# A change to a kernel

A Trainium2 kernel in Tile for eight cores. Each change is traced through the code before it is run; then its result is given, and at the end why.

## The inputs

From the reference program:

~~~python
D_MODEL = 1024
BATCH = 1
SEQ = 512
DEPTH = 1
DIFF_HEADS = 4
DIFF_HD = 64
DIFF_VD = 2 * DIFF_HD
DIFF_W = DIFF_HEADS * DIFF_VD
NSA_HEADS = 8
NSA_KV = 2
NSA_GQ = NSA_HEADS // NSA_KV
NSA_HD = 64
NSA_W = NSA_HEADS * NSA_HD
MIX_W = DIFF_W + NSA_W
CMP_LEN = 32
CMP_STRIDE = 16
CMP_HIDDEN = 256
SLC_BLOCK = 64
SLC_TOPK = 16
WINDOW = 512
Q_BLOCK = 128
SLC_Q_CHUNK = 64
N_BUCKETS = 32
MAX_DISTANCE = 128
N_BIAS_HEADS = DIFF_HEADS + NSA_HEADS
D_FF = -(-8 * D_MODEL // (3 * 256)) * 256
NSA_KV_W = NSA_KV * NSA_HD
N_IN = 3 * DIFF_HEADS * 2 * DIFF_HD + NSA_W + 6 * NSA_KV_W + 3 * NSA_HEADS
NEG = -1e30
EPS = 1e-6
kernel_name = "hymba_diff_nsa_block"
_drawn_inputs = setup_float32
def setup_float32(seed: int = 0) -> dict:
    key = jax.random.key(0)
    ks = jax.random.split(key, 24)
    f32 = jnp.float32
    nrm = lambda k, shape, s: (jax.random.normal(k, shape, f32) * s)
    gain = lambda k, shape: 1.0 + 0.05 * jax.random.normal(k, shape, f32)
    L = DEPTH
    return {
        "x": jax.random.normal(ks[0], (BATCH, SEQ, D_MODEL), f32),
        "norm1": gain(ks[1], (L, D_MODEL)),
        "w_in": nrm(ks[2], (L, D_MODEL, N_IN), D_MODEL ** -0.5),
        "lambda_q1": nrm(ks[3], (L, DIFF_HD), 0.1),
        "lambda_k1": nrm(ks[4], (L, DIFF_HD), 0.1),
        "lambda_q2": nrm(ks[5], (L, DIFF_HD), 0.1),
        "lambda_k2": nrm(ks[6], (L, DIFF_HD), 0.1),
        "diff_subln": gain(ks[7], (L, DIFF_VD)),
        "cmp_pos_k": nrm(ks[8], (L, CMP_LEN, NSA_HD), 0.5),
        "cmp_w1_k": nrm(ks[9], (L, CMP_LEN * NSA_HD, CMP_HIDDEN), (CMP_LEN * NSA_HD) ** -0.5),
        "cmp_w2_k": nrm(ks[10], (L, CMP_HIDDEN, NSA_HD), CMP_HIDDEN ** -0.5),
        "cmp_pos_v": nrm(ks[11], (L, CMP_LEN, NSA_HD), 0.5),
        "cmp_w1_v": nrm(ks[12], (L, CMP_LEN * NSA_HD, CMP_HIDDEN), (CMP_LEN * NSA_HD) ** -0.5),
        "cmp_w2_v": nrm(ks[13], (L, CMP_HIDDEN, NSA_HD), CMP_HIDDEN ** -0.5),
        "nsa_norm": gain(ks[14], (L, NSA_W)),
        "w_out": nrm(ks[15], (L, MIX_W, D_MODEL), MIX_W ** -0.5),
        "norm2": gain(ks[16], (L, D_MODEL)),
        "w_gate": nrm(ks[17], (L, D_MODEL, D_FF), D_MODEL ** -0.5),
        "w_up": nrm(ks[18], (L, D_MODEL, D_FF), D_MODEL ** -0.5),
        "w_down": nrm(ks[19], (L, D_FF, D_MODEL), D_FF ** -0.5),
        "rel_bias": nrm(ks[20], (N_BUCKETS, N_BIAS_HEADS), 0.5),
        "final_norm": gain(ks[21], (D_MODEL,)),
    }
def setup_float32(seed=0):
    import zlib
    import numpy as np
    out = dict(_drawn_inputs(seed))
    spreads = {}
    factors = {'lambda_q1': 4.361, 'lambda_k1': 3.167, 'lambda_q2': 8.0}
    for name, (base, spread) in spreads.items():
        noise = np.random.default_rng([zlib.crc32(name.encode()), seed]).standard_normal(out[name].shape)
        drawn = base * np.exp(spread * noise) if base else spread * noise
        out[name] = __import__('jax').numpy.asarray(drawn.astype(out[name].dtype))
    for name, factor in factors.items():
        out[name] = (out[name] * factor).astype(out[name].dtype)
    return out
def setup_inputs():
    return {k: jnp.asarray(v).astype(jnp.bfloat16) for k, v in setup_float32(0).items()}
~~~

## The kernel

This version passes the check below.

~~~python
import math
from contextlib import ExitStack
import ml_dtypes
import numpy as np
import concourse.bass as bass
from concourse.libnrt import PhysicalAddress, get_dma_mask_from_physical, logical_to_physical_core_id
from concourse.masks import make_identity
from concourse import mybir
AF = mybir.ActivationFunctionType
ALU = mybir.AluOpType
AX = mybir.AxisListType
BF = mybir.dt.bfloat16
F32 = mybir.dt.float32
C8 = ("core_a", "core_b", "hbm")
RG = [list(range(8))]
NEG = -1e30
EPS = 1e-6
def input_shard_spec():
    return {
        "cmp_w1_k": (None, None, C8),
        "cmp_w1_v": (None, None, C8),
        "w_gate": (None, None, C8),
        "w_up": (None, None, C8),
        "w_down": (None, C8, None),
    }
def _bucket(d):
    if d < 16:
        return d
    return min(31, 16 + int(math.log(d / 16) / math.log(8) * 16))
def _tables():
    eye = np.eye(128, dtype=np.float32)
    anti = eye[::-1].copy()
    t = np.arange(512).reshape(4, 128).T
    n = np.arange(32)
    ok = (n[None, None, :] * 16 + 31 <= t[:, :, None]) & (n < 31)
    cmask = np.where(ok, 0.0, NEG).astype(np.float32)
    has = (t >= 31).astype(np.float32)
    hot = np.zeros((128, 384), np.float32)
    for m in range(383):
        d = 255 - m
        if d < 0:
            hot[32, m] = NEG
        else:
            hot[_bucket(d), m] += 1.0
            hot[31, m] -= 1.0
    cst = np.concatenate([anti, cmask.reshape(128, 128), has], axis=1)
    selh = np.zeros((128, 2, 32), np.float32)
    selxh = np.zeros((128, 4, 2, 2, 32), np.float32)
    for p in range(16):
        for h in range(2):
            selh[p::16, h, h * 16 + p] = 1.0
            for hf in range(2):
                for b in range(4):
                    selxh[hf * 64 + b * 16 + p, b, hf, h, h * 16 + p] = 1.0
    selc = np.concatenate([selh.reshape(128, 64), selxh.reshape(128, 512)], axis=1)
    per = np.zeros((8, 128, 68), np.float32)
    for c in range(8):
        g = c // 4
        for d in range(64):
            per[c, g * 64 + d, d] = 1.0
        per[c, g * 64:(g + 1) * 64, 64] = 0.125
        per[c, :, 65] = 1.0 - (c % 2)
        per[c, :, 66] = -float(c % 2)
    i = np.arange(128)
    pair = np.concatenate([
        (i[:, None] % 64 == i[None, :64]),
        (i[:, None] % 16 == i[None, :] % 16),
        (i[:, None] % 64 == i[None, :] % 64) & (i[:, None] < 64),
        (i[:, None] % 64 == i[None, :] % 64),
    ], axis=1).astype(np.float32)
    b = ml_dtypes.bfloat16
    return hot[:33].astype(b), cst.astype(b), selc.astype(b), per.astype(b), pair
def kernel(tc, ins, outs):
    nc = tc.nc
    out = outs[0]
    hot_np, cst_np, selc_np, per_np, pair_np = _tables()
    hot_d = nc.inline_tensor(hot_np, name="c_hot")
    cst_d = nc.inline_tensor(cst_np, name="c_cst")
    selc_d = nc.inline_tensor(selc_np, name="c_selc")
    per_d = nc.inline_tensor(per_np, name="c_per")
    pair_d = nc.inline_tensor(pair_np, name="c_pair")
    PE, DVE, ACT, POOL, SP = nc.tensor, nc.vector, nc.scalar, nc.gpsimd, nc.sync
    with ExitStack() as es:
        sb = es.enter_context(tc.sbuf_pool(name="sb", bufs=1))
        wk = es.enter_context(tc.sbuf_pool(name="wk", bufs=3))
        pmm = es.enter_context(tc.psum_pool(name="pmm", bufs=4))
        ptp = es.enter_context(tc.psum_pool(name="ptp", bufs=2))
        po = es.enter_context(tc.psum_pool(name="po", bufs=2))
        dp = es.enter_context(tc.tile_pool(name="dr", bufs=1, space=bass.MemoryType.DRAM))
        kvT = sb.tile([128, 6, 512], BF, name="kvT")
        gall = sb.tile([64, 8, 64], BF, name="gall")
        dall = sb.tile([64, 8, 128], BF, name="dall")
        nall = sb.tile([64, 8, 64], BF, name="nall")
        hall = [sb.tile([128, 8, 4, 64], BF, name=f"hall{i}") for i in range(2)]
        rball = sb.tile([128, 8, 64], F32, name="rball")
        dr = [sb.tile([128, 1024], BF, name=f"drr{b}") for b in range(4)]
        yall = [dp.tile([128, 1024], BF, name=f"yall{b}") for b in range(4)]
        shared = [kvT, gall, dall, nall, hall[0], hall[1], rball, *dr, *yall]
        ces = ExitStack()
        cc = ces.enter_context(tc.collective(replica_groups=RG, shared_outs=[t[:] for t in shared], sems=len(shared)))
        sem_of = {id(t): cc.sems[i] for i, t in enumerate(shared)}
        total = {}
        def send(dst_tile, dst, src, done=True, **kw):
            key = id(dst_tile)
            inc = cc.remote_dma_broadcast_einops(dst, src, remote_sem=sem_of[key], **kw)
            total[key] = total.get(key, 0) + inc
            if done:
                cc.wait_inc(sem_of[key], total[key], acquire=[dst_tile[:]])
        es.enter_context(tc.manual_schedule())
        xt = sb.tile([128, 4, 1024], BF, name="xt")
        xv = ins["x"][0].rearrange("(b p) d -> p b d", p=128)
        grow = sb.tile([8, 128], BF, name="grow")
        hot = sb.tile([33, 384], BF, name="hot_t")
        tab = sb.tile([33, 2], BF, name="tab")
        DVE.memset(tab[:], 1.0)
        ident = sb.tile([128, 128], BF, name="ident")
        make_identity(nc, ident[:])
        nhalf = sb.tile([128, 64], F32, name="nhalf")
        DVE.memset(nhalf[:], -0.5)
        def filler(n, src, cols, pool=None):
            scr = ptp.tile([128, 512], F32, name="tp") if pool is None else pool.tile([128, 512], F32, name="mm")
            for _ in range(n):
                PE.matmul(scr[:, 0:cols], lhsT=ident[:], rhs=src[:, 0:cols], start=True, stop=True)
        ppid = POOL.partition_id()
        POOL.dma_start(out=tab[0:32, 0:1], in_=ins["rel_bias"][:, bass.ds(ppid + 4, 1)])
        POOL.dma_start(out=tab[0:32, 1:2], in_=ins["rel_bias"][:, bass.ds(ppid // 2, 1)])
        identf = sb.tile([128, 128], F32, name="identf")
        make_identity(nc, identf[:])
        lamv = sb.tile([64, 4], BF, name="lamv")
        for i, nm in enumerate(["lambda_q1", "lambda_k1", "lambda_q2", "lambda_k2"]):
            POOL.dma_start(out=lamv[:, i:i + 1], in_=ins[nm][0].rearrange("(p o) -> p o", o=1))
        SP.dma_start(out=xt[:, 0], in_=xv[:, 0])
        SP.dma_start(out=grow[:], in_=ins["norm1"][0].rearrange("(j p) -> j p", p=128))
        SP.dma_start(out=xt[:, 1], in_=xv[:, 1])
        SP.dma_start(out=hot[:], in_=hot_d[:, :])
        SP.dma_start(out=xt[:, 2], in_=xv[:, 2])
        SP.dma_start(out=xt[:, 3], in_=xv[:, 3])
        pid = SP.partition_id()
        w3 = ins["w_in"][0].rearrange("(a p) d -> p a d", p=128)
        wA = sb.tile([128, 8, 6, 16], BF, name="wA")
        srcA = w3[:, :, 2048:2816].rearrange("p a (u s) -> p a u s", u=6)[:, :, :, bass.ds(pid * 16, 16)]
        for u in range(6):
            SP.dma_start(out=wA[:, :, u], in_=srcA[:, :, u])
        per = sb.tile([128, 68], BF, name="per")
        SP.dma_start(out=per[:], in_=per_d[bass.ds(pid, 1), :, :].rearrange("o p c -> (o p) c"))
        wB = sb.tile([128, 8, 128], BF, name="wB")
        SP.dma_start(out=wB[:, :, 0:64], in_=w3[:, :, bass.ds(pid * 64, 64)])
        SP.dma_start(out=wB[:, :, 64:128], in_=w3[:, :, bass.ds(pid * 64 + 512, 64)])
        fs = sb.tile([2, 384], BF, name="fs")
        fd = dp.tile([2, 384], BF, name="fd")
        wV = sb.tile([128, 8, 131], BF, name="wV")
        wC = sb.tile([128, 8, 64], BF, name="wC")
        cst = sb.tile([128, 260], BF, name="cst")
        anti = cst[:, 0:128]
        cmask = cst[:, 128:256].rearrange("p (b n) -> p b n", b=4)
        hascmp = cst[:, 256:260]
        selc = sb.tile([128, 576], BF, name="selc")
        selh = selc[:, 0:64].rearrange("p (h m) -> p h m", h=2)
        selxh = selc[:, 64:576].rearrange("p (b f h m) -> p b f h m", b=4, f=2, h=2)
        selg = per[:, 0:64]
        def rsqrt(dst, ss, n, scale, cols):
            tmp = wk.tile([128, 8], F32, name="rs_tmp")
            DVE.tensor_scalar(tmp[0:n, 0:cols], ss, scale, EPS, op0=ALU.mult, op1=ALU.add)
            POOL.tensor_tensor(dst, tmp[0:n, 0:cols], nhalf[0:n, 0:cols], op=ALU.pow)
        hT = sb.tile([128, 8, 512], BF, name="hT")
        ss1 = sb.tile([128, 4], F32, name="ss1")
        rs1 = sb.tile([128, 4], F32, name="rs1")
        g1f = sb.tile([128, 8], F32, name="g1f")
        tps = [[pmm.tile([128, 4, 256], BF, name="mm") for _ in range(2)] for _ in range(2)]
        filler(10, ident, 128)
        for b in range(4):
            for j in range(8):
                PE.transpose(tps[b // 2][j // 4][:, j % 4, (b % 2) * 128:(b % 2) * 128 + 128],
                             xt[:, b, j * 128:(j + 1) * 128], ident[:])
            if b == 0:
                pgn = ptp.tile([128, 8], BF, name="tp")
                PE.transpose(pgn[:], grow[:], ident[0:8, 0:8])
                DVE.tensor_copy(g1f[:], pgn[:])
            if b == 1:
                filler(1, xt[:, 0], 512)
            junk = wk.tile([128, 1024], BF, name="junk")
            ACT.activation(junk[:], xt[:, b], AF.Square, accum_out=ss1[:, b:b + 1])
            if b % 2:
                for j in range(8):
                    DVE.tensor_scalar(hT[:, j, (b // 2) * 256:(b // 2) * 256 + 256], tps[b // 2][j // 4][:, j % 4],
                                      g1f[:, j:j + 1], None, op0=ALU.mult)
                    if j == 1:
                        rsqrt(rs1[:, b - 1:b + 1], ss1[:, b - 1:b + 1], 128, 1.0 / 1024, 2)
        pos = sb.tile([32, 2, 64], BF, name="pos")
        POOL.dma_start(out=pos[:, 0, :], in_=ins["cmp_pos_k"][0])
        POOL.dma_start(out=pos[:, 1, :], in_=ins["cmp_pos_v"][0])
        grow2 = sb.tile([13, 128], BF, name="grow2")
        gains = sb.tile([128, 13], F32, name="gains")
        POOL.dma_start(out=grow2[0:8], in_=ins["norm2"][0].rearrange("(j p) -> j p", p=128))
        POOL.dma_start(out=grow2[8:12], in_=ins["nsa_norm"][0].rearrange("(j p) -> j p", p=128))
        POOL.dma_start(out=grow2[12:13], in_=ins["diff_subln"][0:1, :])
        w2 = sb.tile([64, 8, 64], BF, name="w2")
        POOL.dma_start(out=w2[0:32], in_=ins["cmp_w2_k"][0].rearrange("(r p) d -> p r d", p=32))
        POOL.dma_start(out=w2[32:64], in_=ins["cmp_w2_v"][0].rearrange("(r p) d -> p r d", p=32))
        pF = ptp.tile([2, 384], F32, name="tp")
        PE.matmul(pF[:], lhsT=tab[:], rhs=hot[:], start=True, stop=True)
        ACT.copy(fs[:], pF[:])
        SP.dma_start(out=fd[:], in_=fs[:])
        SP.dma_start(out=wC[:], in_=w3[:, :, bass.ds(pid * 64 + 1536, 64)])
        SP.dma_start(out=wV[:, :, 0:128], in_=w3[:, :, bass.ds((pid // 2) * 128 + 1024, 128)])
        SP.dma_start(out=wV[:, :, 128:131], in_=w3[:, :, bass.ds(pid * 3 + 2816, 3)])
        SP.dma_start(out=cst[:], in_=cst_d[:, :])
        T3 = sb.tile([128, 2, 256], BF, name="T3")
        fa = fd[:]
        for i in (1, 0):
            SP.dma_start(out=T3[:, i, :],
                         in_=bass.AP(tensor=fa.tensor, offset=fa.offset + i * 384, ap=[[1, 128], [1, 256]]))
        w1 = sb.tile([128, 2, 16, 32], BF, name="w1")
        wo = sb.tile([128, 8, 1024], BF, name="wo")
        wos = ins["w_out"][0].rearrange("(j p) d -> p j d", p=128)
        wg = sb.tile([128, 8, 352], BF, name="wg")
        wgs = ins["w_gate"][0].rearrange("(j p) d -> p j d", p=128)
        wu = sb.tile([128, 8, 352], BF, name="wu")
        wus = ins["w_up"][0].rearrange("(j p) d -> p j d", p=128)
        wd = sb.tile([128, 3, 1024], BF, name="wd")
        wds = ins["w_down"][0, 0:256].rearrange("(k p) d -> p k d", p=128)
        xo = sb.tile([128, 512], BF, name="xo")
        pairm = sb.tile([128, 448], F32, name="pairm")
        gf = sb.tile([128, 128], BF, name="gf")
        big = [(wo[:, 2 * z:2 * z + 2], wos[:, 2 * z:2 * z + 2]) for z in range(4)]
        for z in range(2):
            big.append((wg[:, 4 * z:4 * z + 4], wgs[:, 4 * z:4 * z + 4]))
            big.append((wu[:, 4 * z:4 * z + 4], wus[:, 4 * z:4 * z + 4]))
        big += [(wd[:, 0], wds[:, 0]), (wd[:, 1], wds[:, 1]), (wd[0:96, 2], ins["w_down"][0, 256:352])]
        def prefetch(n=1):
            for _ in range(n):
                dst, src = big.pop(0)
                ix = (slice(0, 1),) + (0,) * (len(dst.shape) - 2) + (slice(0, 1),)
                DVE.memset(dst[ix], 0.0)
                SP.dma_start(out=dst, in_=src)
        def early_big(n):
            for _ in range(n):
                dst, src = big.pop(0)
                SP.dma_start(out=dst, in_=src)
        def late_small():
            xs = ins["x"][0].rearrange("(b s p) (h c) -> s h b p c", b=4, p=16, h=2)
            for h in range(2):
                SP.dma_start(out=xo[64 * h:64 * h + 64], in_=xs[bass.ds(pid, 1), h])
            SP.dma_start(out=pairm[:], in_=pair_d[:, :])
            SP.dma_start(out=selc[:], in_=selc_d[:, :])
            fn = ins["final_norm"]
            fn = fn[:] if not isinstance(fn, bass.AP) else fn
            SP.dma_start(out=gf[:], in_=bass.AP(tensor=fn.tensor, offset=fn.offset, ap=[[128, 8], [0, 16], [1, 128]]))
        perf = sb.tile([128, 4], F32, name="perf")
        filler(2, xt[:, 1], 512)
        pRB = ptp.tile([128, 512], F32, name="tp")
        for b in range(4):
            PE.matmul(pRB[:, b * 128:(b + 1) * 128], lhsT=rs1[:, b:b + 1].to_broadcast([128, 128]),
                      rhs=identf[:], start=True, stop=True)
        RB = sb.tile([128, 512], F32, name="RB")
        ACT.copy(RB[:], pRB[:])
        pA = pmm.tile([128, 512], F32, name="mm")
        for j in range(8):
            PE.matmul(pA[0:96], lhsT=wA[:, j].rearrange("p u s -> p (u s)"), rhs=hT[:, j, :],
                      start=(j == 0), stop=(j == 7))
        lj = sb.tile([64, 2], F32, name="lj")
        ones = sb.tile([64, 128], F32, name="ones")
        POOL.memset(ones[:], 1.0)
        ls = sb.tile([128, 4], F32, name="ls")
        coef = ls[:, 3:4]
        def lam_a():
            pl = ptp.tile([128, 2], F32, name="tp")
            PE.matmul(pl[:], lhsT=ones[:], rhs=lj[:], start=True, stop=True)
            ACT.activation(ls[:, 0:2], pl[:], AF.Exp)
        def lam_b():
            DVE.tensor_sub(ls[:, 2:3], ls[:, 0:1], ls[:, 1:2])
            DVE.tensor_scalar(ls[:, 2:3], ls[:, 2:3], 0.2, perf[:, 2:3], op0=ALU.add, op1=ALU.mult)
            DVE.tensor_add(ls[:, 3:4], ls[:, 2:3], perf[:, 1:2])
        gdf = sb.tile([128, 8], F32, name="gdf")
        DVE.tensor_mul(lj[:], lamv[:, 0::2], lamv[:, 1::2])
        DVE.tensor_copy(perf[:], per[:, 64:68])
        kvm = sb.tile([96, 512], BF, name="kvm")
        DVE.tensor_mul(kvm[:], pA[0:96], RB[0:96])
        send(kvT, kvT[:], kvm[:], repeat="R (u p) c -> S (R p) u c", sizes={"p": 16})
        DVE.memset(w1[0:1, 0, 0, 0:1], 0.0)
        SP.dma_start(out=w1[:, 0], in_=ins["cmp_w1_k"][0].rearrange("(j p) d -> p j d", p=128))
        SP.dma_start(out=w1[:, 1], in_=ins["cmp_w1_v"][0].rearrange("(j p) d -> p j d", p=128))
        early_big(2)
        pB = pmm.tile([128, 512], F32, name="mm")
        for j in range(8):
            PE.matmul(pB[:], lhsT=wB[:, j, :], rhs=hT[:, j, :], start=(j == 0), stop=(j == 7))
        dqT = sb.tile([64, 512], BF, name="dqT")
        dkT = sb.tile([64, 512], BF, name="dkT")
        DVE.scalar_tensor_tensor(dqT[:], pB[0:64], 0.125, RB[0:64], op0=ALU.mult, op1=ALU.mult)
        DVE.tensor_mul(dkT[:], pB[64:128], RB[64:128])
        rs1c = sb.tile([128, 4], F32, name="rs1c")
        vaug = sb.tile([128, 4, 129], BF, name="vaug")
        gates = sb.tile([128, 4, 3], F32, name="gates")
        DVE.memset(vaug[:, :, 128:129], 1.0)
        vn = sb.tile([128, 2, 4, 65], BF, name="vn")
        DVE.memset(vn[:, :, :, 64:65], 1.0)
        kcp = sb.tile([128, 2, 2, 272], BF, name="kcp")
        DVE.memset(kcp[:, :, :, 256:272], 0.0)
        def projV(z):
            pV = pmm.tile([128, 2, 131], F32, name="mm")
            for i in range(2):
                b = 2 * z + i
                for j in range(8):
                    PE.matmul(pV[:, i, :], lhsT=hT[:, j, b * 128:(b + 1) * 128], rhs=wV[:, j, :],
                              start=(j == 0), stop=(j == 7))
            for i in range(2):
                b = 2 * z + i
                ACT.activation(vaug[:, b, 0:128], pV[:, i, 0:128], AF.Copy, scale=rs1c[:, b:b + 1])
                DVE.tensor_scalar(gates[:, b, :], pV[:, i, 128:131], rs1[:, b:b + 1], None, op0=ALU.mult)
        nqT = sb.tile([128, 512], BF, name="nqT")
        pCs = []
        gh = sb.tile([128, 4], F32, name="gh")
        def gate_act():
            ACT.activation(gates[:], gates[:], AF.Tanh, scale=0.5)
            POOL.tensor_scalar(gates[:], gates[:], 0.5, 0.5, op0=ALU.mult, op1=ALU.add)
            POOL.tensor_mul(gh[:], gates[:, :, 0], hascmp)
        def projC(part):
            if part == 0:
                pCs.append(pmm.tile([128, 512], F32, name="mm"))
            pC = pCs[0]
            for j in range(4 * part, 4 * part + 4):
                for z in range(2):
                    PE.matmul(pC[64 * z:64 * z + 64], lhsT=wC[:, j, :], rhs=hT[:, j, :], start=(j == 0), stop=(j == 7))
            if part == 1:
                DVE.scalar_tensor_tensor(nqT[:], pC[:], perf[:, 0:1], RB[:], op0=ALU.mult, op1=ALU.mult)
        blocks = [("d", q) for q in range(4)] + [("s", q) for q in range(4)] + [("w", q) for q in (3, 2, 1, 0)]
        st = {}
        Od = [None, None]
        On = {}
        dout = sb.tile([128, 4, 128], BF, name="dout")
        acc = sb.tile([128, 4, 64], F32, name="acc")
        nout = sb.tile([128, 4, 64], BF, name="nout")
        def do_S(i):
            m, qi = blocks[i]
            qT, kT, ti = (dqT, dkT[:], 1) if m == "d" else (nqT, kvT[:, 2 if m == "s" else 4, :], 0)
            kl = (qi + 1) * 128
            S = pmm.tile([128, 512], F32, name="mm")
            PE.matmul(S[:, 0:kl], lhsT=qT[:, qi * 128:kl], rhs=kT[:, 0:kl], start=True, stop=False)
            lo = max(0, qi - 1) * 128
            w = kl - lo
            PE.matmul(S[:, lo:kl], lhsT=anti, rhs=T3[:, ti, 256 - w:256], start=False, stop=True)
            nm = wk.tile([128, 1], F32, name="nm")
            DVE.tensor_reduce(out=nm[:], in_=S[:, 0:kl], axis=AX.X, op=ALU.max, negate=True)
            st[i] = (S, nm)
        def do_exp(i):
            m, qi = blocks[i]
            kl = (qi + 1) * 128
            S, nm = st[i]
            P = wk.tile([128, 512], BF, name="P")
            ACT.activation(P[:, 0:kl], S[:, 0:kl], AF.Exp, bias=nm[:])
            st[i] = P
        def do_T(i):
            m, qi = blocks[i]
            kl = (qi + 1) * 128
            P = st[i]
            tp = ptp.tile([128, 512], BF, name="tp")
            for kj in range(qi + 1):
                PE.transpose(tp[:, kj * 128:(kj + 1) * 128], P[:, kj * 128:(kj + 1) * 128], ident[:])
            PT = wk.tile([128, 512], BF, name="PT")
            if (qi == 3 and m != "w") or i == len(blocks) - 1:
                DVE.tensor_copy(PT[:, 0:kl], tp[:, 0:kl])
            else:
                ACT.copy(PT[:, 0:kl], tp[:, 0:kl])
            st[i] = PT
        def do_PV(i):
            m, qi = blocks[i]
            PT = st.pop(i)
            if m == "d":
                if qi % 2 == 0:
                    Od[qi // 2] = po.tile([128, 2, 129], F32, name="O")
                O, V, vw = Od[qi // 2][:, qi % 2, :], vaug, 129
            else:
                if m == "w" and qi == 0:
                    m = "w0"
                if m not in On:
                    On[m] = po.tile([128, 4, 65], F32, name="O")
                O, V, vw = On[m][:, qi, :], vn[:, 0 if m == "s" else 1], 65
            for kj in range(qi + 1):
                PE.matmul(O, lhsT=PT[:, kj * 128:(kj + 1) * 128], rhs=V[:, kj, 0:vw],
                          start=(kj == 0), stop=(kj == qi))
        rcs = sb.tile([128, 4], F32, name="rcs")
        def slc_r():
            DVE.reciprocal(rcs[:], On["s"][:, :, 64])
        def slc_g():
            DVE.tensor_mul(rcs[:], rcs[:], gates[:, :, 1])
        def slc_out():
            DVE.tensor_mul(acc[:], On["s"][:, :, 0:64], rcs[:].unsqueeze(2).to_broadcast([128, 4, 64]))
        def win_out(qs):
            O = On["w0" if qs[0] == 0 else "w"]
            lo, hi = qs[0], qs[-1] + 1
            rc = wk.tile([128, 4], F32, name="rcw")
            DVE.reciprocal(rc[:, lo:hi], O[:, lo:hi, 64])
            DVE.tensor_mul(rc[:, lo:hi], rc[:, lo:hi], gates[:, lo:hi, 2])
            for qi in qs:
                DVE.scalar_tensor_tensor(nout[:, qi, :], O[:, qi, 0:64], rc[:, qi:qi + 1], acc[:, qi, :],
                                         op0=ALU.mult, op1=ALU.add)
        gm = sb.tile([64, 64], BF, name="gm")
        cxs = {}
        def comp_copies():
            pp_ = ptp.tile([64, 2, 32], F32, name="tp")
            for i in range(2):
                PE.matmul(pp_[:, i, :], lhsT=pos[:, i, :], rhs=ident[0:32, 0:32], start=True, stop=True)
            ppv = pp_[:].rearrange("p i (j r) -> p i j r", r=2)
            for par in range(2):
                DVE.tensor_copy(kcp[par * 64:par * 64 + 64, :, 0, 256:272], ppv[:, :, :, par])
            n = 0
            for i in range(2):
                for g in range(2):
                    kv2 = kvT[g * 64:g * 64 + 64, i, :].rearrange("p (u r) -> p u r", r=2)
                    for par in range(2):
                        dst = kcp[par * 64:par * 64 + 64, i, g, 0:256]
                        POOL.tensor_copy(dst, kv2[:, :, par])
        def comp_mm():
            cps = po.tile([64, 2, 33], F32, name="O")
            for j in range(16):
                for i in range(2):
                    PE.matmul(cps[32 * i:32 * i + 32], lhsT=w1[:, i, j, :],
                              rhs=kcp[:, i, :, j:j + 257:8], start=(j == 0), stop=(j == 15))
            cb = sb.tile([64, 1], F32, name="cb")
            DVE.tensor_copy(cb[:], cps[:, 0, 32:33])
            cx = sb.tile([64, 2, 32], F32, name="cx")
            DVE.tensor_scalar(cx[:], cps[:, :, 0:32], cb[:], None, op0=ALU.add)
            cy = sb.tile([64, 2, 32], F32, name="cy")
            POOL.tensor_mul(cy[:], cx[:], cx[:])
            POOL.tensor_scalar(cy[:], cy[:], 0.044715, 1.0, op0=ALU.mult, op1=ALU.add)
            POOL.tensor_mul(cy[:], cy[:], cx[:])
            cxs["x"], cxs["y"] = cx, cy
        def comp_gelu():
            cx, cy = cxs["x"], cxs["y"]
            ACT.activation(cy[:], cy[:], AF.Tanh, scale=0.7978845608028654)
            POOL.tensor_scalar(cy[:], cy[:], 0.5, 0.5, op0=ALU.mult, op1=ALU.add)
            POOL.tensor_mul(gm[:], cy[:].rearrange("p g n -> p (g n)"), cx[:].rearrange("p g n -> p (g n)"))
            send(gall, gall[:], gm[:], repeat="R p f -> S p R f")
        rcd = sb.tile([128, 4], F32, name="rcd")
        def norm_d(z):
            DVE.reciprocal(rcd[:, 2 * z:2 * z + 2], Od[z][:, :, 128])
        def mul_d(z):
            DVE.tensor_mul(dout[:, 2 * z:2 * z + 2, :], Od[z][:, :, 0:128],
                           rcd[:, 2 * z:2 * z + 2].unsqueeze(2).to_broadcast([128, 2, 128]))
        def send_d():
            mul_d(1)
            send(dall, dall[:], dout[:], rearrange="R (S p) b c -> S (b p) R c", sizes={"p": 16})
        def make_vn():
            pv = pmm.tile([128, 2, 4, 64], F32, name="mm")
            for i, u in enumerate((3, 5)):
                for b in range(4):
                    PE.matmul(pv[:, i, b, :], lhsT=kvT[:, u, b * 128:(b + 1) * 128], rhs=selg, start=True, stop=True)
            ACT.copy(vn[:, :, :, 0:64], pv[:])
        kvc = sb.tile([128, 2, 32], BF, name="kvc")
        vc = sb.tile([32, 64], BF, name="vc")
        Pc = sb.tile([128, 4, 32], BF, name="Pc")
        rcc = sb.tile([128, 4], F32, name="rcc")
        def cmp_a():
            for i in range(2):
                pk = pmm.tile([128, 32], F32, name="mm")
                for g in range(2):
                    for r in range(8):
                        PE.matmul(pk[64 * g:64 * g + 64], lhsT=w2[32 * i:32 * i + 32, r, :],
                                  rhs=gall[32 * i:32 * i + 32, r, 32 * g:32 * g + 32],
                                  start=(r == 0), stop=(r == 7))
                DVE.tensor_copy(kvc[:, i, :], pk[:])
        def cmp_b():
            Sc = pmm.tile([128, 192], F32, name="mm")
            for b in range(4):
                PE.matmul(Sc[:, b * 32:b * 32 + 32], lhsT=nqT[:, b * 128:(b + 1) * 128], rhs=kvc[:, 0, :],
                          start=True, stop=True)
            PE.matmul(Sc[0:32, 128:192], lhsT=kvc[:, 1, :], rhs=selg, start=True, stop=True)
            sc = sb.tile([128, 4, 32], F32, name="sc")
            DVE.tensor_add(sc[:], Sc[:, 0:128].rearrange("p (b n) -> p b n", b=4), cmask)
            DVE.tensor_copy(vc[:], Sc[0:32, 128:192])
            cxs["sc"] = sc
        def cmp_m():
            mc = sb.tile([128, 4], F32, name="mc")
            DVE.tensor_reduce(out=mc[:], in_=cxs["sc"][:], axis=AX.X, op=ALU.max)
            cxs["mc"] = mc
        def cmp_s():
            sc = cxs["sc"]
            DVE.tensor_sub(sc[:], sc[:], cxs["mc"][:].unsqueeze(2).to_broadcast([128, 4, 32]))
        def cmp_c():
            ACT.activation(Pc[:], cxs["sc"][:], AF.Exp)
        def cmp_r():
            DVE.tensor_reduce(out=rcc[:], in_=Pc[:], axis=AX.X, op=ALU.add)
        def cmp_r2():
            DVE.reciprocal(rcc[:], rcc[:])
            DVE.tensor_mul(rcc[:], rcc[:], gh[:])
        def cmp_d():
            tpc = pmm.tile([32, 512], BF, name="mm")
            for b in range(4):
                PE.transpose(tpc[:, b * 128:(b + 1) * 128], Pc[:, b, :], ident[:])
            PcT = sb.tile([32, 512], BF, name="PcT")
            ACT.copy(PcT[:], tpc[:])
            cxs["PcT"] = PcT
        def cmp_e():
            PcT = cxs["PcT"]
            Oc = po.tile([128, 4, 64], F32, name="O")
            for b in range(4):
                PE.matmul(Oc[:, b, :], lhsT=PcT[:, b * 128:(b + 1) * 128], rhs=vc[:], start=True, stop=True)
            tcm = sb.tile([128, 4, 64], F32, name="tcm")
            DVE.tensor_mul(tcm[:], Oc[:], rcc[:].unsqueeze(2).to_broadcast([128, 4, 64]))
            cxs["tcm"] = tcm
        def cmp_f():
            DVE.tensor_add(acc[:], acc[:], cxs["tcm"][:])
        oT = sb.tile([128, 8, 64], BF, name="oT")
        def mix_T(z, src):
            tpo = ptp.tile([128, 4, 64], BF, name="tp")
            for j in range(4):
                PE.transpose(tpo[:, j, :], src[:, j * 128:(j + 1) * 128], ident[0:64, 0:64])
            DVE.tensor_mul(oT[:, 4 * z:4 * z + 4, :], tpo[:],
                           gdf[:, 4 * z:4 * z + 4].unsqueeze(2).to_broadcast([128, 4, 64]))
        def mix_mm(z, px, c0, cw, js=range(4)):
            for j in [4 * z + jj for jj in js]:
                for hh in range(2):
                    PE.matmul(px[64 * hh:64 * hh + 64], lhsT=oT[:, j, :],
                              rhs=wo[:, j, hh * 512 + c0:hh * 512 + c0 + cw],
                              start=(j == 4 * z), stop=(j == 4 * z + 3))
        xd = sb.tile([128, 512], F32, name="xd")
        mix = sb.tile([64, 512], BF, name="mix")
        od = sb.tile([64, 4, 128], F32, name="od")
        def diff_a():
            POOL.tensor_add(od[:], dall[:, 0::2, :], dall[:, 1::2, :])
        ssd = sb.tile([64, 4], F32, name="ssd")
        jd = sb.tile([64, 128], F32, name="jd")
        def diff_sq(h0):
            for h in (h0, h0 + 1):
                DVE.scalar_tensor_tensor(jd[:], od[:, h], 1.0, od[:, h], op0=ALU.mult, op1=ALU.mult,
                                         accum_out=ssd[:, h:h + 1])
        def diff_b():
            rsd = sb.tile([64, 4], F32, name="rsd")
            rsqrt(rsd[:], ssd[:], 64, 1.0 / 128, 4)
            POOL.tensor_mul(mix[:].rearrange("p (h v) -> p h v", h=4), od[:],
                            rsd[:].unsqueeze(2).to_broadcast([64, 4, 128]))
        def diff_c():
            mix_T(0, mix[:])
        pxd = []
        def diff_d(js):
            if js[0] == 0:
                pxd.append(pmm.tile([128, 512], F32, name="mm"))
            mix_mm(0, pxd[0], 0, 512, js)
        epsb = sb.tile([128, 1], F32, name="epsb")
        POOL.memset(epsb[:], EPS)
        sqd = sb.tile([1, 1], F32, name="sqd")
        def sq_set():
            ACT.activation(sqd[:], epsb[0:1], AF.Sqrt)
        def root(dst, ss, scale):
            ACT.activation(dst, ss, AF.Sqrt, bias=epsb[:], scale=scale)
            DVE.reciprocal(dst, dst)
        lam_a()
        projC(0)
        lam_b()
        DVE.tensor_scalar(rs1c[:], rs1[:], coef, None, op0=ALU.mult)
        do_S(0)
        do_S(1)
        do_exp(0)
        do_exp(1)
        projC(1)
        pgn2 = ptp.tile([128, 13], BF, name="tp")
        PE.transpose(pgn2[:], grow2[:], ident[0:13, 0:13])
        DVE.tensor_copy(gains[:], pgn2[:])
        DVE.tensor_scalar(gdf[:, 0:4], gains[:, 12:13].to_broadcast([128, 4]), 0.8, None, op0=ALU.mult)
        DVE.tensor_copy(gdf[:, 4:8], gains[:, 8:12])
        comp_copies()
        projV(0)
        pre = {}
        mid = {
            4: [lambda: mul_d(0)],
            5: [send_d],
            8: [cmp_m],
            9: [cmp_c, slc_g],
        }
        post = {
            0: [prefetch, lambda: projV(1)],
            1: [prefetch, gate_act, comp_mm],
            2: [make_vn],
            3: [lambda: norm_d(0), comp_gelu],
            4: [lambda: norm_d(1), prefetch, late_small],
            5: [prefetch],
            6: [cmp_a, diff_a, prefetch],
            7: [cmp_b, prefetch],
            8: [cmp_s, slc_r, lambda: diff_sq(0)],
            9: [cmp_r, slc_out, cmp_d, lambda: diff_sq(2), diff_b],
            10: [cmp_r2, cmp_e],
            11: [cmp_f],
        }
        nb = len(blocks)
        for i in range(nb + 1):
            for f in pre.get(i, []):
                f()
            if i + 2 < nb:
                do_S(i + 2)
            if 1 < i + 1 < nb:
                do_exp(i + 1)
            for f in mid.get(i, []):
                f()
            if i < nb:
                do_T(i)
            if i >= 1:
                do_PV(i - 1)
            for f in post.get(i, []):
                f()
            if i == nb - 1:
                win_out((1, 2, 3))
        sq_set()
        win_out((0,))
        filler(2, wo[:, 0], 512)
        send(nall, nall[:], nout[:], rearrange="R (S p) b c -> S (b p) R c", sizes={"p": 16})
        prefetch(len(big))
        diff_c()
        filler(2, wo[:, 0], 512)
        diff_d((0, 1))
        ssn = sb.tile([64, 1], F32, name="ssn")
        jn = sb.tile([64, 512], F32, name="jn")
        nv = nall[:].rearrange("p r c -> p (r c)")
        mix_T(1, nv)
        diff_d((2, 3))
        DVE.tensor_add(xd[:], pxd[0][:], xo[:])
        ACT.activation(jn[:], nv, AF.Square, accum_out=ssn[:])
        pdup = po.tile([128, 1], F32, name="O")
        rsn = sb.tile([128, 1], F32, name="rsn")
        x2b = sb.tile([128, 512], BF, name="x2b")
        g2v = gains[:, 0:8].rearrange("p (a j) -> p j a", a=2)
        h2T = [sb.tile([128, 2, 2, 64], BF, name=f"h2T{i}") for i in range(2)]
        rb2 = sb.tile([128, 64], F32, name="rb2")
        PE.matmul(pdup[:], lhsT=pairm[0:64, 192:320], rhs=ssn[:], start=True, stop=True)
        root(rsn[:], pdup[:], 1.0 / 512)
        pxn = [pmm.tile([128, 256], F32, name="mm") for _ in range(2)]
        for i in range(2):
            mix_mm(1, pxn[i], 256 * i, 256)
        for i in range(2):
            cs = slice(256 * i, 256 * i + 256)
            DVE.scalar_tensor_tensor(x2b[:, cs], pxn[i][:], rsn[:], xd[:, cs], op0=ALU.mult, op1=ALU.add)
        for i in range(2):
            tph = ptp.tile([128, 2, 2, 64], BF, name="tp")
            for j in range(2):
                PE.transpose(tph[:, j].rearrange("p a r -> p (a r)"),
                             x2b[:, i * 256 + j * 128:i * 256 + j * 128 + 128], ident[:])
            DVE.tensor_mul(h2T[i][:], tph[:], g2v[:, 2 * i:2 * i + 2].unsqueeze(3).to_broadcast([128, 2, 2, 64]))
            send(hall[i], hall[i][:].rearrange("p r k c -> p r (k c)"), h2T[i][:].rearrange("p j a c -> p (j a c)"),
                 repeat="R p f -> S p R f")
            filler(1, wo[:, 0], 512, pmm)
        ssr = sb.tile([128, 1], F32, name="ssr")
        jr = sb.tile([128, 512], F32, name="jr")
        ACT.activation(jr[:], x2b[:], AF.Square, accum_out=ssr[:])
        filler(1, wo[:, 0], 512)
        pq = po.tile([128, 1], F32, name="O")
        PE.matmul(pq[:], lhsT=pairm[:, 320:448], rhs=ssr[:], start=True, stop=True)
        rr2 = sb.tile([128, 1], F32, name="rr2")
        root(rr2[:], pq[:], 1.0 / 1024)
        filler(3, wo[:, 0], 512)
        pr = po.tile([128, 64], F32, name="O")
        PE.matmul(pr[:], lhsT=rr2[0:64].to_broadcast([64, 128]), rhs=pairm[0:64, 0:64], start=True, stop=True)
        DVE.tensor_copy(rb2[:], pr[:])
        send(rball, rball[:], rb2[:], repeat="R p f -> S p R f")
        RB2 = sb.tile([128, 512], F32, name="RB2")
        DVE.tensor_copy(RB2[:].rearrange("p (b r q) -> p b r q", b=4, r=8),
                        rball[:].rearrange("p r (b q) -> p b r q", b=4))
        ffT = sb.tile([128, 3, 512], BF, name="ffT")
        MW = (128, 128, 96)
        def ffn_mm(parts, half):
            for k in range(4):
                c = (k % 2) * 4 + 2 * half + k // 2
                rhs = hall[half][:, :, k, :].rearrange("p r (b q) -> p b r q", b=4)
                for (dst, w, lo, hi, t) in parts:
                    PE.matmul(dst, lhsT=w[:, c, lo:hi], rhs=rhs if t is None else rhs[:, 2 * t:2 * t + 2],
                              start=(half == 0 and k == 0), stop=(half == 1 and k == 3))
        RB2b = sb.tile([128, 256], F32, name="RB2b")
        for t in range(2):
            POOL.tensor_copy(RB2b[64 * t:64 * t + 64], RB2[64 * t:64 * t + 64, 256 * t:256 * t + 256])
        def gate_up(pg, pu, rows, dst):
            gs = wk.tile([128, 512], F32, name="gs")
            sg = wk.tile([128, 512], F32, name="sg")
            s2 = wk.tile([128, 512], F32, name="s2")
            DVE.tensor_mul(gs[0:rows], pg, RB2[0:rows])
            ACT.activation(sg[0:rows], gs[0:rows], AF.Silu)
            DVE.tensor_mul(s2[0:rows], sg[0:rows], RB2[0:rows])
            return lambda: DVE.tensor_mul(dst, s2[0:rows], pu)
        p0 = [pmm.tile([128, 512], F32, name="mm") for _ in range(2)]
        for half in range(2):
            for pt, w in zip(p0, (wg, wu)):
                ffn_mm([(pt[:], w, 0, 128, None)], half)
        gate_up(p0[0][:], p0[1][:], 128, ffT[:, 0, :])()
        pa = po.tile([128, 512], F32, name="O")
        for half in range(2):
            ffn_mm([(pa[0:64], wg, 256, 320, None), (pa[64:128], wu, 256, 320, None)], half)
        gate_up(pa[0:64], pa[64:128], 64, ffT[0:64, 2, :])()
        pb = po.tile([128, 256], F32, name="O")
        for half in range(2):
            ffn_mm([(pb[32 * v:32 * v + 32], (wg, wu)[v % 2], 320, 352, v // 2) for v in range(4)], half)
        gb = wk.tile([128, 256], F32, name="gb")
        sgb = wk.tile([96, 256], F32, name="sgb")
        DVE.tensor_mul(gb[:], pb[:], RB2b[:])
        ACT.activation(sgb[:], gb[0:96], AF.Silu)
        for t in range(2):
            DVE.tensor_mul(ffT[64:96, 2, 256 * t:256 * t + 256], sgb[64 * t:64 * t + 32], gb[64 * t + 32:64 * t + 64])
        p1 = [pmm.tile([128, 512], F32, name="mm") for _ in range(2)]
        for half in range(2):
            ffn_mm([(p1[0][:], wg, 128, 256, None)], half)
        fin = gate_up(p1[0][:], p1[1][:], 128, ffT[:, 1, :])
        sq_set()
        for half in range(2):
            ffn_mm([(p1[1][:], wu, 128, 256, None)], half)
        fin()
        dn = [sb.tile([128, 1024], BF, name=f"dn{b}") for b in range(4)]
        y = [sb.tile([128, 128], BF, name=f"y{b}") for b in range(4)]
        def down(bs):
            pds = [(b, hh, pmm.tile([128, 512], F32, name="mm")) for b in bs for hh in range(2)]
            for ks in (((0, 2), (1,)) if len(bs) > 1 else ((0, 2, 1),)):
                for (b, hh, pd) in pds:
                    for k in ks:
                        kw = 96 if k == 2 else 128
                        PE.matmul(pd[:], lhsT=ffT[0:kw, k, b * 128:(b + 1) * 128],
                                  rhs=wd[0:kw, k, hh * 512:(hh + 1) * 512], start=(k == 0), stop=(k == 1))
            for (b, hh, pd) in pds:
                cs = slice(hh * 512, hh * 512 + 512)
                if hh == 0:
                    DVE.tensor_copy(dn[b][:, cs], pd[:])
                else:
                    ACT.copy(dn[b][:, cs], pd[:])
                if b == 3:
                    send(dr[b], dr[b][:, cs], dn[b][:, cs], done=(hh == 1),
                         rearrange="R (S p) c -> S (R p) c", sizes={"p": 16})
                elif hh == 1:
                    send(dr[b], dr[b][:], dn[b][:], rearrange="R (S p) c -> S (R p) c", sizes={"p": 16})
        fin_t = {}
        def fin_x(b):
            py = po.tile([128, 128], F32, name="O") if b < 2 else pmm.tile([128, 128], F32, name="mm")
            fin_t[b] = py
            for blk in range(8):
                q, h = blk // 2, blk % 2
                PE.matmul(py[32 * q:32 * q + 32], lhsT=selxh[:, b, blk // 4, h, :],
                          rhs=x2b[:, (blk % 4) * 128:(blk % 4) * 128 + 128], start=(h == 0), stop=False)
        def fin_sum(b):
            py = fin_t[b]
            for blk in range(8):
                q, h = blk // 2, blk % 2
                PE.matmul(py[32 * q:32 * q + 32], lhsT=selh[:, h, :], rhs=dr[b][:, blk * 128:blk * 128 + 128],
                          start=False, stop=(h == 1))
            ss3 = sb.tile([128, 1], F32, name=f"ss3{b}")
            j3 = sb.tile([128, 128], F32, name=f"j3{b}")
            ACT.activation(j3[:], py[:], AF.Square, accum_out=ss3[:])
            fin_t[b] = (py, ss3)
        def fin_out(b):
            py, ss3 = fin_t[b]
            p3 = ptp.tile([128, 1], F32, name="tp")
            PE.matmul(p3[:], lhsT=pairm[:, 64:192], rhs=ss3[:], start=True, stop=True)
            rr3 = sb.tile([128, 1], F32, name=f"rr3{b}")
            root(rr3[:], p3[:], 1.0 / 1024)
            DVE.scalar_tensor_tensor(y[b][:], py[:], rr3[:], gf[:], op0=ALU.mult, op1=ALU.mult)
        def gather():
            for arm in tc.SwitchCoreId([mybir.EngineType.Pool, mybir.EngineType.SP], n=128):
                rank = arm.logical % 8
                def phys(r):
                    return logical_to_physical_core_id(arm.logical - rank + r, arm.node_id_4)
                to = phys(0)
                pa = PhysicalAddress.from_phys(to, node_id=arm.node_id_4)
                for b in range(4):
                    own, rest = slice(b * 128, b * 128 + 16), slice(b * 128 + 16, b * 128 + 128)
                    if rank > 0:
                        cc.remote_dma(
                            yall[b][rank * 16:rank * 16 + 16, :].rearrange("p (q c) -> q p c", q=8), y[b][:],
                            remote_sem=sem_of[id(yall[b])], pid=pa.pnc, routing_id=pa.rid,
                            dma_engine_mask=get_dma_mask_from_physical(phys(rank), to))
                    else:
                        arrivals = sum(bin(get_dma_mask_from_physical(phys(r), to)).count("1") for r in range(1, 8))
                        POOL.dma_start(out=out[0, own].rearrange("p (q c) -> q p c", q=8), in_=y[b][:])
                        cc.wait_inc(sem_of[id(yall[b])], arrivals, acquire=[yall[b][:]])
                        SP.dma_start(out=out[0, rest].flatten().rearrange("(a f) -> a f", a=16),
                                     in_=yall[b][16:128].flatten().rearrange("(a f) -> a f", a=16))
        down((0, 1))
        down((2,))
        fin_x(0)
        fin_x(1)
        down((3,))
        fin_sum(0)
        fin_sum(1)
        fin_x(2)
        fin_x(3)
        fin_out(0)
        fin_out(1)
        fin_sum(2)
        fin_sum(3)
        fin_out(2)
        fin_out(3)
        gather()
        ces.close()
~~~

## The check

Each version is built for the chip and then run in the instruction-level simulator with its race detector on. The run must end, and the outputs must be finite and agree with the reference within bounds. A version can fail by a data race, a semaphore race, a deadlock, NaN or inf, wrong values, a read of memory that it has not written, or a refusal by the build. The simulator fills memory that was never written with NaN and refuses most reads of bytes that still belong to an earlier tile. Tile gives a tile its slot at its first write; tiles of one tag take their slots in the order in which the code first writes them, while other ready work may be reordered; a deadlock over slots is found when the kernel is built. The race detector takes semaphore waits and drains, with what follows from them, as order. Queue order serves between TensorE's matmuls and transposes, except in the row-tile case below; on another engine it does not order a compute instruction's write after an earlier compute instruction's read, whatever the distance. It also counts as data races, when nothing orders them, two engines on one PSUM bank and 32-partition quadrant, reads included; two matmuls from different row tiles of one tiling mode into one bank and quadrant; and two Pool instructions in which different Q7 cores both read or both write the same 16 partitions, the cores being counted from each operand's start partition. A wait on an engine's compute instruction covers its earlier compute instructions. Most reads of SBUF or PSUM bytes last written under another tensor's name are refused, padding included.

## Change 1, to the kernel above

~~~diff
--- before.py
+++ after.py
@@ -505,8 +505,10 @@
             tpo = ptp.tile([128, 4, 64], BF, name="tp")
             for j in range(4):
                 PE.transpose(tpo[:, j, :], src[:, j * 128:(j + 1) * 128], ident[0:64, 0:64])
-            DVE.tensor_mul(oT[:, 4 * z:4 * z + 4, :], tpo[:],
-                           gdf[:, 4 * z:4 * z + 4].unsqueeze(2).to_broadcast([128, 4, 64]))
+            if z == 0:
+                ACT.activation(oT[:, 0:4, :], tpo[:], AF.Copy, scale=gdf[:, 0:1])
+            else:
+                DVE.tensor_mul(oT[:, 4:8, :], tpo[:], gdf[:, 4:8].unsqueeze(2).to_broadcast([128, 4, 64]))
         def mix_mm(z, px, c0, cw, js=range(4)):
             for j in [4 * z + jj for jj in js]:
                 for hh in range(2):
@@ -522,8 +524,8 @@
         jd = sb.tile([64, 128], F32, name="jd")
         def diff_sq(h0):
             for h in (h0, h0 + 1):
-                DVE.scalar_tensor_tensor(jd[:], od[:, h], 1.0, od[:, h], op0=ALU.mult, op1=ALU.mult,
-                                         accum_out=ssd[:, h:h + 1])
+                POOL.scalar_tensor_tensor(jd[:], od[:, h], 1.0, od[:, h], op0=ALU.mult, op1=ALU.mult,
+                                          accum_out=ssd[:, h:h + 1])
         def diff_b():
             rsd = sb.tile([64, 4], F32, name="rsd")
             rsqrt(rsd[:], ssd[:], 64, 1.0 / 128, 4)
@@ -574,10 +576,10 @@
             3: [lambda: norm_d(0), comp_gelu],
             4: [lambda: norm_d(1), prefetch, late_small],
             5: [prefetch],
-            6: [cmp_a, diff_a, prefetch],
+            6: [cmp_a, diff_a, lambda: diff_sq(0), lambda: diff_sq(2), prefetch],
             7: [cmp_b, prefetch],
-            8: [cmp_s, slc_r, lambda: diff_sq(0)],
-            9: [cmp_r, slc_out, cmp_d, lambda: diff_sq(2), diff_b],
+            8: [cmp_s, slc_r, diff_b],
+            9: [cmp_r, slc_out, cmp_d],
             10: [cmp_r2, cmp_e],
             11: [cmp_f],
         }
@@ -601,30 +603,32 @@
                 win_out((1, 2, 3))
         sq_set()
         win_out((0,))
-        filler(2, wo[:, 0], 512)
+        filler(1, wo[:, 0], 512)
         send(nall, nall[:], nout[:], rearrange="R (S p) b c -> S (b p) R c", sizes={"p": 16})
         prefetch(len(big))
         diff_c()
+        filler(1, wo[:, 0], 512)
+        diff_d(range(4))
         filler(2, wo[:, 0], 512)
-        diff_d((0, 1))
         ssn = sb.tile([64, 1], F32, name="ssn")
         jn = sb.tile([64, 512], F32, name="jn")
         nv = nall[:].rearrange("p r c -> p (r c)")
         mix_T(1, nv)
-        diff_d((2, 3))
-        DVE.tensor_add(xd[:], pxd[0][:], xo[:])
         ACT.activation(jn[:], nv, AF.Square, accum_out=ssn[:])
         pdup = po.tile([128, 1], F32, name="O")
+        filler(1, wo[:, 0], 512)
+        DVE.tensor_add(xd[:], pxd[0][:], xo[:])
         rsn = sb.tile([128, 1], F32, name="rsn")
         x2b = sb.tile([128, 512], BF, name="x2b")
         g2v = gains[:, 0:8].rearrange("p (a j) -> p j a", a=2)
         h2T = [sb.tile([128, 2, 2, 64], BF, name=f"h2T{i}") for i in range(2)]
         rb2 = sb.tile([128, 64], F32, name="rb2")
-        PE.matmul(pdup[:], lhsT=pairm[0:64, 192:320], rhs=ssn[:], start=True, stop=True)
-        root(rsn[:], pdup[:], 1.0 / 512)
         pxn = [pmm.tile([128, 256], F32, name="mm") for _ in range(2)]
         for i in range(2):
             mix_mm(1, pxn[i], 256 * i, 256)
+            if i == 0:
+                PE.matmul(pdup[:], lhsT=pairm[0:64, 192:320], rhs=ssn[:], start=True, stop=True)
+        root(rsn[:], pdup[:], 1.0 / 512)
         for i in range(2):
             cs = slice(256 * i, 256 * i + 256)
             DVE.scalar_tensor_tensor(x2b[:, cs], pxn[i][:], rsn[:], xd[:, cs], op0=ALU.mult, op1=ALU.add)
~~~

### Trace

1. Hunks in order.
 - `mix_T`: for z == 0 the PSUM evacuation of `tpo` (tag "tp") moves from DVE to ACT, with scale `gdf[:, 0:1]`. For z == 1 it stays on DVE with literal slices 4:8.
 - `diff_sq`: `scalar_tensor_tensor` with `accum_out` moves from DVE to POOL. It touches `jd`, `od` and `ssd`.
 - `post`: both `diff_sq` calls move to 6, right after `diff_a`. `diff_b` moves from 9 to 8.
 - Tail: fillers are split, `diff_d` becomes one `range(4)` call, the `xd` add moves later, the `pdup` matmul goes between the two `mix_mm(1, ...)` calls, and `root(rsn)` comes after them. Tags "tp", "mm" and "O" are touched.

2. Does one scale column replace four? The old code multiplied block j by `gdf[:, j]`. The writer is `DVE.tensor_scalar(gdf[:, 0:4], gains[:, 12:13].to_broadcast([128, 4]), 0.8, ...)`, so columns 0 to 3 all hold 0.8 times the same diff_subln gain on each partition. Column 0 therefore serves j = 0, 1, 2 and 3. Columns 4:8 come from `gains[:, 8:12]`, which differ, and z == 1 still uses all four. The values are equal.

3. Operands of the ACT Copy: the input is `tpo` [128, 4, 64] bf16 in PSUM, and the output is `oT[:, 0:4, :]`, the same shape, bf16 in SBUF. ScalarE may read any dtype from PSUM, and the write goes to SBUF, so the 4-byte PSUM write rule is not touched. The scale is a [128, 1] F32 pointer, the form already used for `vaug` with `rs1c[:, b:b + 1]`. According to the Trainium skill, copy is filler in every activation table set, so `sq_set()` before it does not leave the function missing.

4. Can ACT block here? Its tail order is `sq_set`, the Copy, the Square for `ssn`, then `root(rsn)`. The Copy waits for four PE transposes of `mix`. `mix` is made by POOL in `diff_b`, long before. PE does not wait on a later ACT instruction before those transposes. The `tpo` bank is written by PE and read by ACT only, with Tile's dependency on the tile between them.

5. POOL `diff_sq`: is any operand in PSUM? `od`, `jd` and `ssd` are all `sb` tiles, so the ban on GpSimd touching PSUM is not met. The dtypes are F32, with 64 partitions starting at 0. The instruction reads `od[:, h]` twice, multiplies by 1.0 and sums into `ssd[:, h:h + 1]`. Whether `accum_out` is accepted for this instruction on GpSimd is not settled by the Trainium skill: it describes the accumulator output for VectorE and ScalarE, and neither grants nor denies it for Pool. No printed line uses it on POOL. This stays an open legality risk (H).

6. Pool against Pool: `diff_a` writes `od` from partition 0 over 64 partitions, so cores 0 to 3 handle it. `diff_sq` reads `od` from partition 0, so core k reads what core k wrote. The four calls h = 0, 1, 2, 3 all write `jd` at partitions 0 to 63, again with the same core on each 16 partitions. The cross-core case does not arise, and the read-after-write on `od` and write-after-write on `jd` are dependencies that Tile tracks between named tiles.

7. First writes: `ssd` gets columns 0:1, 1:2 from `diff_sq(0)` and 2:3, 3:4 from `diff_sq(2)`, both at post 6. `diff_b` at post 8 reads `ssd[:]` whole, after all four. `rsqrt` does a DVE `tensor_scalar` into `rs_tmp`, then POOL `pow`, then the POOL multiply into `mix`. DVE now needs a POOL completion, which is an ordinary cross-engine dependency.

8. Could the earlier placement hang? POOL at post 6 waits for `dall`, as `diff_a` did before. `dall` is filled by every core's `send_d` at mid 5, which needs `mul_d(1)`, hence `norm_d(1)` at post 4 and the PV of diff block 3 at i = 4. None of those needs that core's `diff_sq` or `diff_b`. DVE at post 8 waits on POOL's sums, and POOL before that waits on nothing that DVE issues after post 8. `cmp_a` on PE at post 6 waits on `gall`, sent at post 3. No cycle among cores.

9. `diff_d(range(4))`: `js[0] == 0` holds for a range, so `pxd` gets its tile. In `mix_mm(0, ...)` j runs 0 to 3 with start at 0 and stop at 3, for hh = 0 and 1 writing partitions 0:64 and 64:128. Those are different quadrants of one bank, so the hh = 1 start does not clear hh = 0's bits. The accumulation is the same as the old two calls. `wo` chunks 0 to 3 are in z = 0 and 1 of `big`, loaded by `early_big(2)`.

10. Slots of "tp" (2): the tail order is now filler, `tpo`(0), filler, filler(2), `tpo`(1), filler, then `tph` twice. Each filler tile is only written by PE and then released. `tpo`(0) is freed by ACT's Copy, `tpo`(1) by the DVE multiply. The worst case is a filler waiting on the Copy, which itself needs only the transposes already issued. No instruction waits for a later one in this chain.

11. Slots of "mm" (4) and "O" (2): `pxd`, `pxn[0]`, `pxn[1]` take three mm slots, then the h2T filler a fourth. The `xd` add releases `pxd` and is issued before the first use of `xd` in the `x2b` operation. `pdup` is first written between the `pxn` groups. It is still the first O tile after the attention ones, ahead of `pq` and `pr`. Its previous slot holders were read by `win_out((1, 2, 3))`, `win_out((0,))` or `cmp_e`, all issued earlier.

12. The matmul inserted between groups: `pdup` has its own bank, so its `start=True` cannot clear `pxn[0]`'s bits, and that group has already stopped at j = 7. The operands are `pairm[0:64, 192:320]` and `ssn` [64, 1], whose only writer is the ACT Square above in program order. `pairm` is loaded in `late_small`. `root(rsn)` follows and is before the `x2b` read of `rsn`.

13. The moved `xd` add reads `pxd[0]` after all eight matmuls, and `xo` from `late_small`. Its bank is touched by PE and DVE with the data dependency between them. The fillers read `wo[:, 0]`, complete from `early_big`, and write their own "tp" bank.

14. Weighing: data, slots, flags and cross-core waits all close. The riskiest new access is POOL's `accum_out` into `ssd`. Its memory order is closed by `rsqrt(rsd[:], ssd[:], ...)` at post 8, after both calls at post 6. Its legality is the only residue, and no printed line refuses it. The forecast is a pass, with a build refusal as the main alternative.

Verdict before the run: it passes the check (chance of passing: 63 in 100).

### Result

The version was refused by the build.

~~~text
ValueError: I-691: Engine Pool is invalid for TensorScalarPtr instruction. Must be DVE. A scalar_tensor_tensor runs only on the Vector engine (DVE), and the compiler refuses the program. Use nc.vector.scalar_tensor_tensor
~~~

## Trying a fix

Step 5 left this legality open: I-691 names Engine Pool for `POOL.scalar_tensor_tensor` in `diff_sq`, the only such call. A repair must supply the sums without it: Pool squares with `tensor_mul`, DVE sums with `tensor_reduce`, both printed forms, so the squaring stays on Pool at post 6.

~~~diff
--- before.py
+++ after.py
@@ -522,9 +522,9 @@
             POOL.tensor_add(od[:], dall[:, 0::2, :], dall[:, 1::2, :])
         ssd = sb.tile([64, 4], F32, name="ssd")
-        jd = sb.tile([64, 128], F32, name="jd")
+        jd = sb.tile([64, 4, 128], F32, name="jd")
         def diff_sq(h0):
-            for h in (h0, h0 + 1):
-                POOL.scalar_tensor_tensor(jd[:], od[:, h], 1.0, od[:, h], op0=ALU.mult, op1=ALU.mult,
-                                          accum_out=ssd[:, h:h + 1])
+            hs = slice(h0, h0 + 2)
+            POOL.tensor_mul(jd[:, hs], od[:, hs], od[:, hs])
+            DVE.tensor_reduce(out=ssd[:, hs], in_=jd[:, hs], axis=AX.X, op=ALU.add)
         def diff_b():
             rsd = sb.tile([64, 4], F32, name="rsd")
~~~

The refused instruction is gone. Each reduce writes two columns of `ssd` from its own half of `jd`, before `diff_b` reads all four. `jd` grows by 1,536 bytes per partition. DVE now waits at post 6 for Pool and thus for `dall`, whose sends at mid 5 need nothing later, so no cycle arises. The remaining risk is a fault in the tail that the refusal hid, such as an order of slots; a pass is likely. Chance of passing: 82 in 100.

The patched version passed the check.

The run confirms that the build accepts Pool's `tensor_mul` with DVE's `tensor_reduce`, and that the order, slots and values pass; the patched version was not run on a chip. The patch cures the fault for the check. It gives up the sum on Pool, and DVE now waits for `dall` at post 6; the reduce could stand in `diff_b` instead. "left this legality open" is too wide: step 5 doubted only `accum_out`.

## Why change 1 failed

The rule is about the pair of engine and instruction: a `scalar_tensor_tensor` runs on DVE alone, with or without an accumulator output. It comes from the build's message. Operand memory, dtypes and order play no part in the refusal. Before the change the same call stood on DVE, and that choice of engine protected it.

On a chip. The build refuses this version, so no program exists and nothing reaches a chip.

The trace in hindsight. Step 5 went wrong. Beyond the operands' memory, dtypes and partitions, it asked only whether `accum_out` is accepted on GpSimd, wrote "No printed line uses it on POOL", and left "an open legality risk (H)". Step 14 then forecast a pass, adding that "no printed line refuses it". The absence of a refusal was taken as permission, and the doubt was put on the accumulator rather than on the instruction itself.

The printed code pointed further. Every other `scalar_tensor_tensor` is on DVE: `dqT`, `nqT`, `nout`, `x2b` and `y[b]`. POOL's computing is `tensor_tensor`, `tensor_mul`, `tensor_add`, two-immediate `tensor_scalar`, `tensor_copy` and `memset`. That shows the instruction was new to POOL, though only the build's message gives the refusal.

The trace named no second fault, and the patched version showed none.

To carry over. When an instruction moves to another engine, check that the instruction itself exists there, apart from its operands and accumulator: `scalar_tensor_tensor` belongs to DVE alone. An engine and instruction pair with no precedent in the kernel should count as a main risk, not a residue.
